# A change to a kernel

A Trainium2 kernel in Tile. Each change is traced through the code before it is run; then its result is given, and at the end why.

## The inputs

From the reference program:

~~~python
D_MODEL = 2048
BATCH = 1
SEQ = 128
DEPTH = 1
DEC_BATCH = 1
DEC_SEQ = 256
PAST_LEN = 128
GRID_W = 64
CHUNK = 128
EPS = 1e-6
M_HEADS = 4
M_DK = 256
M_DV = 256
M_WIDTH = M_HEADS * M_DV
R_HEADS = 8
R_DK = 128
R_DV = 128
R_WIDTH = R_HEADS * R_DV
ROPE_BASE = 10000.0
ROPE_FREQS = R_DK // 4
S_HEADS = 16
S_P = 64
S_GROUPS = 2
S_N = 128
S_WIDTH = S_HEADS * S_P
CONV_W = 4
CONV_CH = S_WIDTH + 2 * S_GROUPS * S_N
D_FF = 4 * D_MODEL
N_BRANCH = 3
IN_SIZES = (M_HEADS * M_DK, M_HEADS * M_DK, M_WIDTH, M_WIDTH, 2 * M_HEADS, 2 * M_HEADS,
            R_HEADS * R_DK, R_HEADS * R_DK, R_WIDTH, R_WIDTH,
            S_WIDTH, CONV_CH, 2 * S_HEADS,
            N_BRANCH * D_MODEL)
IN_COLS = sum(IN_SIZES)
kernel_name = "hybrid_mlstm_retnet_ssd_diffusion_step"
_first_inputs = setup_inputs
_narrow_inputs = setup_inputs
~~~

The reference program's inputs, by name, type and shape:

~~~text
x_prompt: float32 [1, 128, 2048]
x_sample: float32 [1, 256, 2048]
c: float32 [1, 2048]
state_mlstm_C: float32 [1, 1, 2, 4, 256, 256]
state_mlstm_n: float32 [1, 1, 2, 4, 256]
state_mlstm_m: float32 [1, 1, 2, 4]
state_ret: float32 [1, 1, 2, 8, 128, 128]
state_ssd: float32 [1, 1, 2, 16, 64, 128]
c_ctx: float32 [2048]
w_mod: float32 [1, 2048, 12288]
b_mod: float32 [1, 12288]
norm_mix_g: float32 [1, 2048]
norm_mlp_g: float32 [1, 2048]
w_in: float32 [1, 2048, 16944]
m_igate_b: float32 [1, 2, 4]
m_fgate_b: float32 [1, 2, 4]
m_norm_g: float32 [1, 1024]
r_decay: float32 [1, 2, 8]
r_norm_g: float32 [1, 1024]
s_conv_w: float32 [1, 4, 1536]
s_conv_b: float32 [1, 1536]
s_dt_bias: float32 [1, 2, 16]
s_a_log: float32 [1, 2, 16]
s_d: float32 [1, 16]
s_norm_g: float32 [1, 1024]
w_br_m: float32 [1, 1024, 2048]
w_br_r: float32 [1, 1024, 2048]
w_br_s: float32 [1, 1024, 2048]
w_out: float32 [1, 2048, 2048]
w_ff1: float32 [1, 2048, 8192]
w_ff2: float32 [1, 8192, 2048]
final_norm_g: float32 [2048]
~~~

## The kernel

This version passes the check below. Parts that the changes do not touch are left out, as marked.

~~~python
from collections import deque
from contextlib import ExitStack
import concourse.bass as bass
import concourse.tile as tile
from concourse import mybir
from concourse._compat import with_exitstack
F32 = mybir.dt.float32
F32R = mybir.dt.float32r
AF = mybir.ActivationFunctionType
ALU = mybir.AluOpType
PSUM = bass.MemoryType.PSUM
DRAM = bass.MemoryType.DRAM
D = 2048
T = 384
KT = D // 128
DFF = 8192
EPS = 1e-6
MQ, MK, MV, MO, MI = 0, 1024, 2048, 3072, 4096
RQ, RK, RV, RG = 4112, 5136, 6160, 7184
SZ, SX, SDT, GL = 8208, 9232, 10768, 10800
GRP = ((0, 0, 128), (1, 128, 384))
CW = {}
CWID = 0
for _n, _s in (("ident", 128), ("wkp", 2), ("sel2", 2), ("mm", 1), ("dm", 1), ("dmm", 1), ("sgn", 1), ("eps", 2),
               ("triU", 128), ("triL", 128), ("relF", 128), ("relB", 128), ("bigF", 128), ("bigB", 128),
               ("pqF", 128), ("pqB", 128), ("cosq", 128), ("sinq", 128), ("cosk", 128), ("sink", 128), ("ones", 128)):
    CW[_n] = (CWID, _s)
    CWID += _s
CW0 = CW["triU"][0]
class Block:
# ... lines 31 to 36 stand in the diff
                norm_mlp_g, w_in, m_igate_b, m_fgate_b, m_norm_g, r_decay, r_norm_g, s_conv_w, s_conv_b,
                s_dt_bias, s_a_log, s_d, s_norm_g, w_br_m, w_br_r, w_br_s, w_out, w_ff1, w_ff2,
                final_norm_g, y_prompt, y_sample, new_C, new_n, new_m, new_ret, new_ssd):
    nc = tc.nc
    act, dve, pool, pe, sp = nc.scalar, nc.vector, nc.gpsimd, nc.tensor, nc.sync
    RAWB, SPB = 6, 3
    class Pool:
        def __init__(self, name, side="left", space=None):
            self.st = ExitStack()
            kw = {"space": space} if space is not None else {"side": side, "reuse_waits": "tile"}
            self.p = self.st.enter_context(tc.tile_pool(name=name, bufs=1, **kw))
        def __call__(self, shape, name, bufs=1, tag=None, dt=F32):
            return self.p.tile(shape, dt, name=name, tag=tag or name, bufs=bufs)
        def close(self):
            self.st.close()
    psum = Pool("psum", space=PSUM)
    dram = Pool("dram", space=DRAM)
    cst = Pool("cst")
    strm = Pool("strm")
# ... lines 56 to 62 stand in the diff
        return strm([128, 1024], "raw", bufs=RAWB)
    def r3(ap, a):
        return ap.rearrange("p (a b) -> p a b", a=a)
    def rnd(out, in_, **kw):
        act.activation(out=out, in_=in_, func=AF.Copy, **kw)
    def tt(eng, out, a, b, op):
        eng.tensor_tensor(out=out, in0=a, in1=b, op=op)
    def bcast(ap, axis, n):
        u = ap.unsqueeze(axis)
        s = list(u.shape)
        s[axis] = n
        return u.to_broadcast(s)
    def mm(out, l, r, start=True, stop=True):
        pe.matmul(out, l, r, start=start, stop=stop)
    def tp(out, in_):
        n = in_.shape[0]
        pe.transpose(out, in_, ident[0:n, 0:n])
    raw_list, unit_list = [], []
    raws, splits, done = {}, {}, set()
    pos = {"raw": 0, "split": 0, "used": 0}
# ... lines 83 to 92 stand in the diff
            unit_list.append((blk, len(raw_list) - 1, k0, uk))
            tune["due"] += tune["rate"]
            if mods and tune["due"] >= 1:
                m = mods.popleft()
                tune["due"] -= 3 if m[2] == 7 else 1
                raw_list.append((mod_src(*m), 2))
                unit_list.append((Block("M", m, None, KT), len(raw_list) - 1, 0, 1))
    def raw_done(i):
        done.add(i)
        while pos["used"] in done:
            done.discard(pos["used"])
            pos["used"] += 1
    def emit_raws():
        while pos["raw"] < min(len(raw_list), pos["used"] + RAWB):
            src, nk = raw_list[pos["raw"]]
            t = raw_tile()
            sp.dma_start(out=r3(t, nk), in_=src)
            raws[pos["raw"]] = t
            pos["raw"] += 1
    def emit_splits(n):
        while pos["split"] < min(n, len(unit_list)):
            i = pos["split"]
            blk, ri, k0, uk = unit_list[i]
# ... lines 116 to 119 left out
            if blk.kind != "M":
                s = raws.pop(ri)
                hi = strm([128, 1024], "whi", bufs=SPB, dt=F32R)
                lo = strm([128, 1024], "wlo", bufs=SPB, dt=F32R)
                rnd(hi, s)
                tt(dve, lo, s, hi.bitcast(F32), ALU.subtract)
                splits[i] = (r3(hi, uk), r3(lo, uk))
                raw_done(ri)
            pos["split"] += 1
    def flush_evac():
        for b in pend_evac:
            b.evac(b.ps)
            b.ps = None
            if b.post:
                b.post()
        pend_evac.clear()
    def later(n, fn):
        delayed.append([n, fn])
    def run_delayed(everything=False):
        cur = delayed[:]
        delayed.clear()
        for e in cur:
            e[0] -= 1
            if e[0] <= 0 or everything:
                e[1]()
            else:
                delayed.append(e)
    def bg_steps(n):
        while n and bg:
            try:
                next(bg[0])
                n -= 1
            except StopIteration:
                bg.popleft()
# ... lines 154 to 202 stand in the diff
    def K(n):
        o, s = CW[n]
        return cp[:, o:o + s]
    ident, ones = K("ident"), K("ones")
    start = Pool("start", "right")
    xt = start([128, 3, D], "xt")
    xsrc = [x_prompt[0], x_sample[0, 0:128], x_sample[0, 128:256]]
    crow = start([32, 128], "crow")
    vr1 = start([64, 128], "vr1")
    def rows(v):
        return v.rearrange("(a b) -> a b", b=128)
    sp.dma_start(out=crow[0:16], in_=rows(c_ctx))
    sp.dma_start(out=crow[16:32], in_=rows(c[0]))
    sp.dma_start(out=cp[:, 0:CW0], in_=cpack[:, 0:CW0])
    for i in range(3):
        sp.dma_start(out=xt[:, i], in_=xsrc[i])
    for o, v in ((0, norm_mix_g[0]), (16, norm_mlp_g[0]), (32, b_mod[0, 0:D]), (48, b_mod[0, D:2 * D])):
        sp.dma_start(out=vr1[o:o + 16], in_=rows(v))
# ... lines 221 to 231 left out
    def load_later(dst, src):
        later_loads.append(lambda: sp.dma_start(out=dst, in_=src))
    cs = cst([128, KT, 32], "cs")
    pool.memset(cs, 0.0)
    zero = cs[0:1].bitcast(mybir.dt.bfloat16)[:, :, 32:64]
    zcol = cs[0:1].bitcast(mybir.dt.bfloat16).rearrange("p k (m e) -> p (k m) e", e=8)[:, :, 4]
    pt = bank()
    tp(pt[:, 0:32], crow)
    for v in range(2):
        act.activation(out=cs[:, :, v], in_=pt[:, 16 * v:16 * v + 16], func=AF.Silu)
    pt = bank()
    tp(pt[:, 0:64], vr1)
# ... lines 244 to 246 left out
    dve.tensor_scalar(out=b_sc, in0=b_sc, scalar1=1.0, scalar2=None, op0=ALU.add)
# ... lines 248 to 251 left out
    def take_vectors(vr2, vr3):
        p = bank()
        tp(p[:, 0:84], vr2)
        tp(p[:, 84:100], vr3)
        dve.tensor_copy(out=vec[:, 64:164], in_=p[:, 0:100])
    scr_mod = dram([2, 2, D], "scr_mod")
    macc = cst([128, 2, 512], "macc")
    dq = deque()
    def mod_src(m, q, r):
        o = m * D + 512 * q
        return w_mod[0, 256 * r:256 * r + 256, o:o + 512].rearrange("(k p) f -> p k f", p=128)
    def mod_init(m, q):
        o = m * D + 512 * q
        for v in range(2):
            sp.dma_start(out=macc[0:1, v], in_=b_mod[0:1, o:o + 512])
# ... lines 267 to 270 left out
    def mod_tile(m, q, r, t, ri):
        t = r3(t, 2)
        def op(kk, v):
            dve.scalar_tensor_tensor(out=macc[:, v], in0=t[:, kk], scalar=cs[:, 2 * r + kk, v:v + 1], in1=macc[:, v],
                                     op0=ALU.mult, op1=ALU.add)
        def last():
            op(1, 1)
            raw_done(ri)
        dq.extend((lambda: op(0, 0), lambda: op(0, 1), lambda: op(1, 0), last))
        if r == 7:
            dq.extend((None, lambda: mod_end(m, q)))
    def mod_end(m, q):
        p = bank()
        if m in (3, 4):
            for j in range(4):
                for v in range(2):
                    mm(p[:, 2 * j + v:2 * j + v + 1], macc[:, v, 128 * j:128 * j + 128], ones[:, 0:1])
            kk = slice(4 * q, 4 * q + 4)
            pv = r3(p[:, 0:8], 4)
            if m == 3:
                dve.tensor_copy(out=shF[:, kk], in_=pv)
            else:
                dve.scalar_tensor_tensor(out=scF[:, kk], in0=pv, scalar=1.0, in1=bcast(gmlp[:, kk], 2, 2),
                                         op0=ALU.add, op1=ALU.mult)
        else:
            for v in range(2):
                mm(p[32 * v:32 * v + 32], ones[:, 0:32], macc[:, v])
            row = macc[0:64, 0]
            act.copy(out=row, in_=p[0:64])
            for v in range(2):
                later(1, lambda v=v: sp.dma_start(out=scr_mod[0 if m == 2 else 1, v:v + 1, 512 * q:512 * q + 512],
# ... lines 302 to 316 left out
    for i in range(3):
        act.activation(out=junk[:, D * i:D * i + D], in_=xt[:, i], func=AF.Square, accum_out=ss[:, i:i + 1])
    act.activation(out=rst, in_=ss, func=AF.Sqrt, scale=1.0 / D, bias=K("eps")[:, 0:1])
    dve.reciprocal(out=rst, in_=rst)
    scA, shA, scF, shF = (cst([128, KT, 2], n) for n in ("scA", "shA", "scF", "shF"))
# ... lines 322 to 328 left out
    for g, (k0, n) in enumerate(groups):
        seq = [("m", (g, m, hf), w_mod[0, 1024 * hf:1024 * hf + D // n, m * D + 128 * k0:m * D + 128 * k0 + 128 * n], KT // n)
               for m in (1, 0) for hf in range(n)]
        ws = [("w", (g, u), w_in[0, 128 * k0:128 * k0 + 128 * n, GL + D + 1024 // n * u:GL + D + 1024 // n * u + 1024 // n], n)
              for u in range(2 * n)]
        todo.extend(seq + ws if n == 1 else seq[0:2] + ws[0:2] + seq[2:4] + ws[2:4])
    def st_pump():
        while todo and held[todo[0][0]] < (4 if todo[0][0] == "m" else RAWB):
            kind, key, src, nk = todo.popleft()
            held[kind] += 1
            t = start([128, 2048], "mraw", bufs=4) if kind == "m" else raw_tile()
            sp.dma_start(out=r3(t, nk), in_=src.rearrange("(k p) f -> p k f", p=128))
            (mraw if kind == "m" else wraw)[key] = r3(t, nk)
    def st_scale(g):
        k0, n = groups[g]
        xi = xt[:, :, 128 * k0:128 * k0 + 128 * n]
        tt(pool, xi, xi, bcast(rst, 2, 128 * n), ALU.mult)
    def st_gemv(g, m):
# ... lines 347 to 349 left out
        if m == 1:
            mps[g] = bank("gemv")
        o = 0 if m else 128 * n
        for hf in range(n):
            t = mraw.pop((g, m, hf))
            nk = KT // n
            for kk in range(nk):
                k = nk * hf + kk
                q = k % 4
                mm(mps[g][32 * q:32 * q + 32, o:o + 128 * n], cs[:, k], t[:, kk], k < 4, k >= 12)
            held["m"] -= 1
        if m == 0:
            p = mps.pop(g)
            mps[g] = macc[:, g % 2, 0:256 * n]
            act.copy(out=mps[g], in_=p[:, 0:256 * n])
# ... lines 365 to 367 left out
    def st_vec(g):
        if g >= NG:
            return
        k0, n = groups[g]
        r = mps.pop(g)
        p = bank()
        for j in range(2 * n):
            mm(p[:, 2 * j:2 * j + 2], r[:, 128 * j:128 * j + 128], K("sel2"))
        kk = slice(k0, k0 + n)
        tt(dve, scA[:, kk], r3(p[:, 0:2 * n], n), bcast(b_sc[:, kk], 2, 2), ALU.add)
        tt(dve, scA[:, kk], scA[:, kk], bcast(gmix[:, kk], 2, 2), ALU.mult)
        tt(dve, shA[:, kk], r3(p[:, 2 * n:4 * n], n), bcast(b_sh[:, kk], 2, 2), ALU.add)
    def st_build(g):
        if g >= NG:
            return
        k0, n = groups[g]
        for k in range(k0, k0 + n):
            p = bank()
            for c_ in range(3):
                tp(p[:, 128 * c_:128 * c_ + 128], xt[:, c_, 128 * k:128 * k + 128])
            t = start([128, T], "ht", bufs=2)
            for v, a, b in GRP:
                if k % 2:
                    act.activation(out=t[:, a:b], in_=p[:, a:b], func=AF.Identity, scale=scA[:, k, v:v + 1],
                                   bias=shA[:, k, v:v + 1])
                else:
                    dve.tensor_scalar(out=t[:, a:b], in0=p[:, a:b], scalar1=scA[:, k, v:v + 1],
                                      scalar2=shA[:, k, v:v + 1], op0=ALU.mult, op1=ALU.add)
            rnd(hhi[:, k], t)
            tt(dve, hlo[:, k], t, hhi[:, k].bitcast(F32), ALU.subtract)
    def st_split(i):
# ... lines 399 to 403 left out
        s_ = wraw.pop((g, u))
        hi = strm([128, n, w], "whi", bufs=SPB, dt=F32R)
        lo = strm([128, n, w], "wlo", bufs=SPB, dt=F32R)
        rnd(hi, s_)
        tt(dve, lo, s_, hi.bitcast(F32), ALU.subtract)
        wsp[i] = (hi, lo)
        held["w"] -= 1
        st_pump()
    def st_half(i, half):
        g, u = units[i]
        k0, n = groups[g]
        if half:
            st_split(i + 2)
        wh, wl = wsp[i]
        nc_ = 8 // n
        for c_ in range(nc_ // 2 * half, nc_ // 2 * half + nc_ // 2):
            p = gbank()[:, 0:T]
            q = slice(128 * c_, 128 * c_ + 128)
            for kk in range(n):
                k = k0 + kk
                mm(p, wh[:, kk, q], hhi[:, k], kk == 0, False)
                mm(p, wh[:, kk, q], hlo[:, k], False, False)
                mm(p, wl[:, kk, q], hhi[:, k], False, kk == n - 1)
            a = acc[:, nc_ * u + c_]
            if g == 0:
                act.copy(out=a, in_=p)
            elif n == 1 and c_ % 2:
                t = start([128, T], "at", bufs=2)
                act.copy(out=t, in_=p)
                tt(pool, a, a, t, ALU.add)
            else:
                tt(dve, a, a, p, ALU.add)
# ... lines 436 to 438 left out
    def g_prep(hf):
# ... lines 440 to 444 left out
        for lo_, n, w, o in ((0, 4, 4, 0), (16, 2, 16, 16)):
# ... lines 446 to 448 left out
            rnd(dh, src)
            tt(dve, dl, src, dh.bitcast(F32), ALU.subtract)
        gates_w.append((gh, gl_))
# ... lines 452 to 465 left out
    for g, (k0, n) in enumerate(groups):
# ... lines 467 to 496 left out
    gps = gbank()
    for k in range(KT):
        gh, gl_ = gates_w[k // 8]
        mm(gps[:, 0:T], gh[:, k % 8], hhi[:, k], k == 0, False)
        mm(gps[:, 0:T], gh[:, k % 8], hlo[:, k], False, False)
        mm(gps[:, 0:T], gl_[:, k % 8], hhi[:, k], False, k == KT - 1)
    for r_ in range(2):
        t = raws[r_] = raw_tile()
        sp.dma_start(out=r3(t, 4), in_=w_in[0, 512 * r_:512 * r_ + 512, MQ:MQ + 256].rearrange("(k p) f -> p k f", p=128))
    pos["raw"] = 2
    for j in range(4):
        sp.dma_start(out=scr_g[KT + 4 * j:KT + 4 * j + 4].rearrange("k p t -> p k t"), in_=acc[:, 4 * j:4 * j + 4])
    start.close()
    gt = Pool("gt", "right")
    ypm = Pool("ypm", "right")
    Pm = P["m"] = Pool("pm", "right")
# ... lines 513 to 517 left out
    def gates():
        z = Pm([128, T], "z", bufs=2, tag="W")
        act.activation(out=z, in_=gps[:, 0:T], func=AF.Identity, bias=biasv)
# ... lines 521 to 525 left out
        dve.tensor_scalar(out=zp, in0=z, scalar1=K("sgn"), scalar2=0.0, op0=ALU.mult, op1=ALU.max)
        act.activation(out=u, in_=az, func=AF.Exp, scale=-1.0)
        act.activation(out=alog, in_=alog, func=AF.Exp)
        yield
        dve.tensor_scalar(out=p, in0=u, scalar1=2.0, scalar2=None, op0=ALU.add)
        dve.reciprocal(out=p, in_=p)
# ... lines 532 to 534 left out
        yield
        for n in (15, 13, 11, 9, 7, 5, 3):
            dve.scalar_tensor_tensor(out=p, in0=p, scalar=1.0 / n, in1=s2, op0=ALU.add, op1=ALU.mult)
            if n == 9:
                yield
        dve.scalar_tensor_tensor(out=p, in0=p, scalar=1.0, in1=s, op0=ALU.add, op1=ALU.mult)
# ... lines 541 to 543 left out
        act.copy(out=sh, in_=spl[64:128])
# ... lines 545 to 555 left out
        for c_ in range(3):
# ... lines 557 to 561 left out
        for c_ in range(3):
# ... lines 563 to 565 left out
        act.copy(out=CS, in_=cp_[0:64, 0:T])
# ... lines 567 to 570 left out
        for c_ in range(3):
# ... lines 572 to 607 left out
        sp.dma_start(out=scr[0], in_=TT)
        sp.dma_start(out=scr[1], in_=E)
        sp.dma_start(out=scr[2], in_=CS)
        sp.dma_start(out=scr3, in_=e3[:, 0:3])
# ... lines 612 to 638 left out
        sp.dma_start(out=asc, in_=scr3.partition_broadcast(128))
# ... lines 640 to 680 left out
        for c_ in range(3):
# ... lines 682 to 685 left out
        act.copy(out=ktok[:, 2], in_=b1[:, 0:256])
        yield
        sT = bank()
        for c_ in range(3):
# ... lines 690 to 735 left out
        for c_ in range(3):
# ... lines 737 to 762 left out
        dve.reciprocal(out=sq[:, 0:3], in_=sq[:, 0:3])
# ... lines 764 to 780 left out
    mods.extend((m, q, r) for m, q in quarters for r in range(8))
    mod_begin()
    tune.update(rate=0.6, pops=3)
# ... lines 784 to 790 left out
        p_ = bank()
# ... lines 792 to 804 left out
    for h in range(4):
        strip(W, MO + 256 * h, KT, h_op, m_evac_o(h), pre=drain if h == 3 else None, post=m_end if h == 3 else None)
# ... lines 807 to 810 left out
    def s_conv(j):
        def f(ps):
            Ps = P["s"]
            acs = []
            for i in range(2):
# ... lines 816 to 822 left out
                act.activation(out=ac, in_=xp[:, 0:387], func=AF.Identity, scale=convw[:, 0, ct:ct + 1],
                               bias=convb[:, ct:ct + 1])
# ... lines 825 to 841 left out
    def s_scan(g):
# ... lines 843 to 879 left out
        def outs(c_):
# ... lines 881 to 888 left out
            if c_:
                for d in range(2):
# ... lines 891 to 894 left out
                    tt(pool, yo, yo, t, ALU.add)
        h0 = Ps([128, 2, 4, 128], "h0", tag="ys_")
        hT = Ps([128, 2, 2, 512], "hT")
        for d in range(2):
            for j in range(4):
                hh = 8 * g + 2 * j
                sp.dma_start(out=h0[:, d, j], in_=state_ssd[0, 0, d, hh:hh + 2].rearrange("h p n -> (h p) n"))
# ... lines 902 to 905 left out
        for c_ in range(3):
            q = slice(128 * c_, 128 * c_ + 128)
            p_ = bank()
            for j in range(4):
                tp(p_[:, 128 * j:128 * j + 128], xc[g][:, j, q])
            act.copy(out=xtok[:, c_], in_=p_)
        yield
        p_ = bank()
        cb = bank()
        for c_ in range(3):
            q = slice(128 * c_, 128 * c_ + 128)
            tp(p_[:, q], BT[:, q])
            mm(cb[:, q], BT[:, q], CT[:, q])
        dve.tensor_copy(out=btok, in_=r3(p_[:, 0:T], 3))
        cbm = Ps([128, 2, T], "cbm")
        for d, tri in ((0, "triU"), (1, "triL")):
            tt(dve, r3(cbm[:, d], 3), r3(cb[:, 0:T], 3), bcast(K(tri), 1, 3), ALU.mult)
        yield
        for d in range(2):
            p_ = bank()
            for j in range(4):
                tp(p_[:, 128 * j:128 * j + 128], h0[:, d, j])
            act.copy(out=hT[:, d, 0], in_=p_)
        xws = []
        for a in range(2):
            for d in range(2):
                xw = Ps([128, 512], "xw", bufs=4, tag="t2")
                tt(pool, r3(xw, 8), r3(xtok[:, a * (1 + d)], 8), bcast(wdt[:, a * (1 + d), hd[d]], 2, 64), ALU.mult)
                xws.append(xw)
        yield
        for d in range(2):
            p_ = bank()
            for j in range(4):
                mm(p_[:, 128 * j:128 * j + 128], xws[d][:, 128 * j:128 * j + 128], btok[:, 0])
            so = Ps([128, 4, 128], "so", bufs=4, tag="t2")
            act.copy(out=so, in_=r3(p_, 4))
            for j in range(4):
                hh = 8 * g + 2 * j
                later(1, lambda d=d, j=j, hh=hh, so=so: sp.dma_start(
                    out=new_ssd[0, 0, d, hh:hh + 2].rearrange("h p n -> (h p) n"), in_=so[:, j]))
        pipe(0)
        yield
        for d in range(2):
            p_ = bank()
            mm(p_, btok[:, 1 + d], xws[2 + d])
            tt(pool, r3(hT[:, d, 1], 8), r3(hT[:, d, 0], 8), bcast(asc[:, hd[d], 1 + d], 2, 64), ALU.mult)
            tt(dve, hT[:, d, 1], hT[:, d, 1], p_, ALU.add)
        pipe(1)
        yield
        ys = Ps([128, 3, 512], "ys_")
        for n in range(2, 8):
            pipe(n)
            yield
        for j in range(4):
            p_ = bank()
            i = 4 * g + j
            for c_ in range(3):
                tp(p_[:, 128 * c_:128 * c_ + 128], ys[:, c_, 128 * j:128 * j + 128])
            act.copy(out=y_s[:, i], in_=p_[:, 0:T])
            if j % 2:
                yield
    def s_evac_z(j):
        def f(ps):
# ... lines 969 to 972 left out
            for i in range(2):
# ... lines 974 to 978 left out
                act.activation(out=sqs if ct == 0 else s2, in_=y_s[:, ct], func=AF.Square)
                if ct:
                    tt(pool, sqs, sqs, s2, ALU.add)
                pool.tensor_scalar(out=y_s[:, ct], in0=y_s[:, ct], scalar1=gs[:, ct:ct + 1], scalar2=None, op0=ALU.mult)
        return f
    def s_end():
        p_ = bank()
        mm(p_[:, 0:T], ones, SS["sqs"])
        run_delayed(True)
        P["s"].close()
        P["hl"] = Pool("hl", "right")
        Rs = P["Rs"] = P["hl"]([128, T], "Rs")
        act.activation(out=Rs, in_=p_[:, 0:T], func=AF.Sqrt, scale=1.0 / 1024, bias=K("eps")[:, 0:1])
        dve.reciprocal(out=Rs, in_=Rs)
        P["yhi"] = P["hl"]([128, 8, T], "yhi", dt=F32R)
        P["ylo"] = [None] * 8
        P["r"] = Pool("pr", "right")
        r_begin()
        yield
    tune["rate"] = 0.0
    strip(W, SX + 1024, KT, h_op, s_conv(4))
    strip(W, SX + 1280, KT, h_op, s_conv(5))
    for j in range(4):
        strip(W, SX + 256 * j, KT, h_op, s_conv(j))
    ahead = set((1, j) for j in range(8))
    def gate_ahead(b, j, pool_, tag):
        def f(ps):
            for i in range(2):
                sg = P[pool_]([128, T], "ga_", bufs=2, tag=tag)
                act.activation(out=sg, in_=ps[i][:, 0:T], func=AF.Sigmoid)
                later(1, lambda i=i, sg=sg: sp.dma_start(out=scr_g[b * KT + 2 * j + i], in_=sg))
        ahead.add((b, j))
        strip(W, GL + b * D + 256 * j, KT, h_op, f)
    tune.update(rate=0.25, pops=2)
    for j in range(4):
        gate_ahead(0, j, "s", "ac")
    for j in range(4):
        strip(W, SZ + 256 * j, KT, h_op, s_evac_z(j), pre=drain if j == 3 else None, post=(lambda: bg.append(s_end())) if j == 3 else None)
    RR = {}
    def r_begin():
# ... lines 1019 to 1022 left out
        for d in range(2):
            act.activation(out=RR["wk"][:, 8 * d:8 * d + 8], in_=lg[:, 8 * d:8 * d + 8], func=AF.Exp,
                           scale=K("wkp")[:, d:d + 1])
        act.activation(out=RR["g128"], in_=lg, func=AF.Exp, scale=128.0)
    def r_tok(ps):
        return [ps[0][:, 0:256], ps[0][:, 256:512], ps[1][:, 0:256]]
    def r_evac_qk(p, which):
        def f(ps):
# ... lines 1031 to 1033 left out
            act.activation(out=t[:, 0], in_=src[0], func=AF.Copy, scale=1.0 if which == "q" else 128.0 ** -0.5)
            for c_ in (1, 2):
                cos, sin = (K(n + which)[:, 64 * c_ - 64:64 * c_] for n in ("cos", "sin"))
                t1, t2 = Pr([128, 4, 64], "rt1"), Pr([128, 4, 64], "rt2")
                s4 = src[c_].rearrange("p (a b) -> p a b", b=64)
                tt(dve, t1, s4, bcast(cos, 1, 4), ALU.mult)
                tt(dve, t2, s4, bcast(sin, 1, 4), ALU.mult)
                o4 = t[:, c_].rearrange("p (h x b) -> p h x b", h=2, x=2)
                t1v, t2v = (x.rearrange("p (h x) b -> p h x b", x=2) for x in (t1, t2))
                tt(pool, o4[:, :, 0], t1v[:, :, 0], t2v[:, :, 1], ALU.subtract)
                tt(pool, o4[:, :, 1], t1v[:, :, 1], t2v[:, :, 0], ALU.add)
            heads.setdefault(p, {})[which] = t
        return f
    def r_evac_v(p):
        def f(ps):
            t = P["r"]([128, 3, 256], "vtok", bufs=2)
            src = r_tok(ps)
            for c_ in range(3):
                act.copy(out=t[:, c_], in_=src[c_])
            heads[p]["v"] = t
            bg.append(r_scan(p))
        return f
    def r_scan(p):
        Pr = P["r"]
        Hd = heads.pop(p)
        qt, kt, v = Hd["q"], Hd["k"], Hd["v"]
        s0 = Pr([128, 2, 2, 128], "s0")
        for hh in range(2):
            for d in range(2):
                sp.dma_start(out=s0[:, hh, d], in_=state_ret[0, 0, d, 2 * p + hh])
        o = Pr([128, 2, T], "o")
        rs = Pr([128, 8], "rs")
        for hh in range(2):
            h = 2 * p + hh
            hs = slice(128 * hh, 128 * hh + 128)
            Dm, e2 = Pr([128, 128], "Dm"), Pr([128, 128], "e2", tag="PT")
            act.activation(out=Dm, in_=K("relF"), func=AF.Exp, scale=lg[:, h:h + 1])
            act.activation(out=e2, in_=K("relB"), func=AF.Exp, scale=lg[:, 8 + h:9 + h])
            tt(pool, Dm, Dm, K("triU"), ALU.mult)
            tt(pool, e2, e2, K("triL"), ALU.mult)
            tt(pool, Dm, Dm, e2, ALU.add)
            wq = Pr([128, 2, 128], "wq")
            for d, n in ((0, "pqF"), (1, "pqB")):
                act.activation(out=wq[:, d], in_=K(n), func=AF.Exp, scale=lg[:, 8 * d + h:8 * d + h + 1])
            qT, kT = Pr([128, T], "qT"), Pr([128, T], "kT")
            for src, dst in ((qt, qT), (kt, kT)):
                p_ = bank()
                for c_ in range(3):
                    tp(p_[:, 128 * c_:128 * c_ + 128], src[:, c_, hs])
                act.copy(out=dst, in_=p_[:, 0:T])
            yield
            sT = bank()
            for c_ in range(3):
                q = slice(128 * c_, 128 * c_ + 128)
                mm(sT[:, q], kT[:, q], qT[:, q])
# ... lines 1089 to 1093 left out
            u = bank()
            vw = Pr([128, 2, 2, 128], "vw")
            for d in range(2):
                for a, c_ in ((0, 0), (1, 1 + d)):
                    act.activation(out=vw[:, d, a], in_=v[:, c_, hs], func=AF.Copy,
                                   scale=RR["wk"][:, 8 * d + h:8 * d + h + 1])
            yield
            for d in range(2):
                for a, c_ in ((0, 0), (1, 1 + d)):
                    i = 2 * a + d
                    mm(u[:, 128 * i:128 * i + 128], kt[:, c_, hs], vw[:, d, a])
            so = Pr([128, 2, 128], "so", bufs=2)
            act.copy(out=so, in_=r3(u[:, 0:256], 2))
            s1 = Pr([128, 2, 128], "s1")
            for d in range(2):
                later(1, lambda d=d, so=so, h=h: sp.dma_start(out=new_ret[0, 0, d, h], in_=so[:, d]))
                dve.scalar_tensor_tensor(out=s1[:, d], in0=s0[:, hh, d], scalar=RR["g128"][:, 8 * d + h:8 * d + h + 1],
                                         in1=u[:, 256 + 128 * d:384 + 128 * d], op0=ALU.mult, op1=ALU.add)
            yield
            op = bank()
            for c_ in range(3):
                q = slice(128 * c_, 128 * c_ + 128)
                mm(op[:, q], PT[:, q], v[:, c_, hs], True, c_ == 0)
                if c_:
                    for d in range(2):
                        S = s0[:, hh, d] if c_ == 1 + d else s1[:, d]
                        mm(op[:, q], qs[:, d, 128 * c_ - 128:128 * c_], S, False, d == 1)
            act.copy(out=o[:, hh], in_=op[:, 0:T])
            yield
# ... lines 1123 to 1125 left out
            dve.tensor_reduce(out=rh, in_=r3(jk, 3), axis=mybir.AxisListType.X, op=ALU.add)
            act.activation(out=rh, in_=rh, func=AF.Sqrt, scale=1.0 / 128, bias=K("eps")[:, 0:1])
            dve.reciprocal(out=rh, in_=rh)
            tt(pool, r3(o[:, hh], 3), r3(o[:, hh], 3), bcast(rh, 2, 128), ALU.mult)
        yield
        yield
        for hh in range(2):
            i = 2 * p + hh
            p_ = bank()
            for c_ in range(3):
                tp(p_[:, 128 * c_:128 * c_ + 128], o[:, hh, 128 * c_:128 * c_ + 128])
            RR[i] = P["hl"]([128, T], "y_r", tag="ylo%d" % i)
            act.activation(out=RR[i], in_=p_[:, 0:T], func=AF.Copy, scale=gr[:, i:i + 1])
        yield
    def y_split(i, src):
        rnd(P["yhi"][:, i], src)
        if P["ylo"][i] is None:
            P["ylo"][i] = P["hl"]([128, T], "ylo%d" % i, dt=F32R)
        tt(dve, P["ylo"][i], src, P["yhi"][:, i].bitcast(F32), ALU.subtract)
# ... lines 1145 to 1152 left out
    def r_end():
        run_delayed(True)
        P["r"].close()
        P["g"] = Pool("pg", "right")
# ... lines 1157 to 1159 left out
    tune.update(rate=0.25, pops=2)
    for p in range(4):
        strip(W, RQ + 256 * p, KT, h_op, r_evac_qk(p, "q"), "B2")
        strip(W, RK + 256 * p, KT, h_op, r_evac_qk(p, "k"), "B2")
        strip(W, RV + 256 * p, KT, h_op, r_evac_v(p), "B2")
    for p in range(4):
        strip(W, RG + 256 * p, KT, h_op, r_evac_g(p), pre=drain if p == 3 else None, post=r_end if p == 3 else None)
# ... lines 1167 to 1170 left out
    def g_load(n):
        if n < len(seq) and seq[n] in ahead:
# ... lines 1173 to 1175 left out
            sp.dma_start(out=sg, in_=scr_g[o:o + 2].rearrange("k p t -> p k t"))
# ... lines 1177 to 1182 left out
    def b_evac(n):
        def f(ps):
            b, j = seq[n]
            mg, sg = P["mg"], GG.pop(n)
            for i in range(2):
# ... lines 1188 to 1192 left out
                else:
                    tt(dve, sg[:, i], ps[i][:, 0:T], sg[:, i], ALU.mult)
                    tt(pool, mg[:, k], mg[:, k], sg[:, i], ALU.add)
            g_load(n + 2)
        return f
    def load_branch(src):
        def g():
            for i in range(0, 8, 2):
                y_split(i, src[:, i])
                y_split(i + 1, src[:, i + 1])
                if i < 6:
                    yield
        drain()
        bg.append(g())
        bg_steps(1)
    def mh_begin():
        hp.close()
        P["mh"] = Pool("mh", "left")
# ... lines 1211 to 1213 left out
            mg_split(k)
    def mg_split(k):
        rnd(P["mhi"][:, k], P["mg"][:, k])
        tt(dve, P["mlo"][:, k], P["mg"][:, k], P["mhi"][:, k].bitcast(F32), ALU.subtract)
    def merged_end():
        mg_split(14)
        mg_split(15)
        P["g"].close()
        P["hl"].close()
        P["ys"].close()
        ypm.close()
        gt.close()
        x2_begin()
    tune.update(rate=0.6, pops=3)
    after = {7: lambda: load_branch(y_m), 15: lambda: load_branch(P["y_s"]), 23: merged_end}
    for n, (b, j) in enumerate(seq):
        if (b, j) not in ahead:
# ... lines 1231 to 1237 stand in the diff
        for i in range(3):
            sp.dma_start(out=x2[:, i], in_=xsrc[i])
        P["o"] = Pool("po", "right")
        ga = P["ga"] = P["o"]([128, 2, D], "ga")
        for v in range(2):
            sp.dma_start(out=ga[:, v], in_=scr_mod[0, v].partition_broadcast(128))
        P["sso"] = P["o"]([128, 3, 4], "sso")
        P["r2"] = P["o"]([128, 3], "r2")
        dve.memset(P["r2"], 1.0)
        P["xa"] = P["o"]([128, KT, T], "xa")
    def m_op(k):
        return P["mhi"][:, k], P["mlo"][:, k]
    def o_evac(n):
# ... lines 1251 to 1314 stand in the diff
        return P["h2i"][:, k], P["h2l"][:, k]
    def a_op(k):
        return P["ahi"][:, k], P["alo"][:, k]
    def f1_evac(j):
        def f(ps):
            for i in range(2):
                k = 2 * j + i
                t = P["f"]([128, T], "tr", bufs=2, tag="t2")
                act.activation(out=t, in_=ps[i][:, 0:T], func=AF.Relu)
                tt(pool, t, t, t, ALU.mult)
                rnd(P["ahi"][:, k], t)
                tt(dve, P["alo"][:, k], t, P["ahi"][:, k].bitcast(F32), ALU.subtract)
        return f
    def f2_evac(fc, n):
# ... lines 1329 to 1345 stand in the diff
        P["fg"] = P["e"]([128, D], "fg")
        sp.dma_start(out=P["fg"], in_=final_norm_g.partition_broadcast(128))
    def gf_load():
        print("mods left", len(mods), len(dq))
        while dq:
            pop_mods(1)
        run_delayed(True)
        for v in range(2):
# ... lines 1354 to 1380 stand in the diff
    P["x"].close()
    strm.close()
    cst.close()
    dram.close()
    psum.close()
_INS = ["x_prompt", "x_sample", "c", "state_mlstm_C", "state_mlstm_n", "state_mlstm_m", "state_ret", "state_ssd",
        "c_ctx", "w_mod", "b_mod", "norm_mix_g", "norm_mlp_g", "w_in", "m_igate_b", "m_fgate_b", "m_norm_g",
        "r_decay", "r_norm_g", "s_conv_w", "s_conv_b", "s_dt_bias", "s_a_log", "s_d", "s_norm_g", "w_br_m",
        "w_br_r", "w_br_s", "w_out", "w_ff1", "w_ff2", "final_norm_g"]
_OUTS = [((1, 128, 2048), "float32"), ((1, 256, 2048), "float32"), ((1, 1, 2, 4, 256, 256), "float32"),
         ((1, 1, 2, 4, 256), "float32"), ((1, 1, 2, 4), "float32"), ((1, 1, 2, 8, 128, 128), "float32"),
         ((1, 1, 2, 16, 64, 128), "float32")]
def _constants():
    import numpy as np
    f = np.float32
    cp = np.zeros((128, CWID), f)
    def put(n, v):
# ... lines 1398 to 1400 left out
    put("ident", j == i)
# ... lines 1402 to 1409 left out
    put("ones", 1.0)
# ... lines 1411 to 1421 left out
    put("mm", (p < 64) & (r < 4))
# ... lines 1423 to 1426 left out
    put("eps", EPS)
    return cp
def kernel(**inputs):
# ... lines 1430 to 1436 left out
    for name in ["cpack"] + _INS:
        a = _constants() if name == "cpack" else _np.ascontiguousarray(inputs[name])
        arrays[f"in_{name}_dram"] = a
        args.append(nc.dram_tensor(f"in_{name}_dram", a.shape, _mybir.dt.from_np(a.dtype), kind="ExternalInput").ap())
    for i, (shape, dtype) in enumerate(_OUTS):
        dt = _mybir.dt.from_np(_np.dtype(dtype))
        args.append(nc.dram_tensor(f"out_{i}_dram", shape, dt, kind="ExternalOutput").ap())
# ... lines 1444 to 1448 left out
~~~

## The check

Each version is built for the chip and then run in the instruction-level simulator with its race detector on. The run must end, and the outputs must be finite and agree with the reference within bounds. A version can fail by a data race, a semaphore race, a deadlock, NaN or inf, wrong values, a read of memory that it has not written, or a refusal by the build. The simulator fills memory that was never written with NaN and refuses most reads of bytes that still belong to an earlier tile. Tile gives a tile its slot at its first write; tiles of one tag take their slots in the order in which the code first writes them, while other ready work may be reordered; a deadlock over slots is found when the kernel is built.

## Change 1, to the kernel above

~~~diff
--- before.py
+++ after.py
@@ -31,6 +31,7 @@
     def __init__(self, kind, operand, evac, kt, post=None, pre=None, sync=False):
         self.kind, self.operand, self.evac, self.kt = kind, operand, evac, kt
         self.post, self.pre, self.sync, self.ps, self.pops = post, pre, sync, None, 0
+        self.work, self.hold = [], 0
 @with_exitstack
 def hybrid_step(ctx: ExitStack, tc: tile.TileContext, cpack, x_prompt, x_sample, c, state_mlstm_C,
                 state_mlstm_n, state_mlstm_m, state_ret, state_ssd, c_ctx, w_mod, b_mod, norm_mix_g,
@@ -56,7 +57,7 @@
     hp = Pool("hp")
     P = {}
     def bank(name="sb"):
-        return psum([128, 512], name, bufs=3, tag="s")
+        return psum([128, 512], name, bufs=4, tag="s")
     def gbank(name="gb"):
         return psum([128, 512], name, bufs=4, tag="g")
     def raw_tile():
@@ -83,10 +84,10 @@
     pend_evac, bg, delayed = [], deque(), []
     tune = {"bg": 1, "rate": 0.0, "due": 0.0, "pops": 3}
     mods = deque()
-    def strip(w, c0, kt, operand, evac, kind="A", row0=0, post=None, pre=None, sync=False):
+    def strip(w, c0, kt, operand, evac, kind="A", row0=0, post=None, pre=None, sync=False, hold=0):
         uk, ncol = (2, 512) if kind == "B5" else (4, 256)
         blk = Block(kind, operand, evac, kt, post, pre, sync)
-        blk.pops = tune["pops"]
+        blk.pops, blk.hold = tune["pops"], hold
         for k0 in range(0, kt, uk):
             a = row0 + k0 * 128
             raw_list.append((w[a:a + uk * 128, c0:c0 + ncol].rearrange("(k p) f -> p k f", p=128), uk))
@@ -154,49 +155,58 @@
     def drain():
         while bg:
             bg_steps(1)
+    def products(blk):
+        n = blk.kt - 1
+        if blk.kind == "A":
+            for k, wh, wl in blk.work:
+                ah, al = blk.operand(k)
+                for cc in range(2):
+                    o, q = blk.ps[cc][:, 0:T], slice(128 * cc, 128 * cc + 128)
+                    mm(o, wh[:, q], ah, k == 0, False)
+                    mm(o, wh[:, q], al, False, False)
+                    mm(o, wl[:, q], ah, False, k == n)
+        elif blk.kind == "B2":
+            for k, wh, wl in blk.work:
+                ah, al = blk.operand(k)
+                for t in range(3):
+                    o, q = blk.ps[t // 2][:, 256 * (t % 2):256 * (t % 2) + 256], slice(128 * t, 128 * t + 128)
+                    mm(o, ah[:, q], wh, k == 0 and t == 2, False)
+                    mm(o, ah[:, q], wl, False, False)
+                    mm(o, al[:, q], wh, False, k == n and t > 0)
+        else:
+            for t in range(3):
+                o, q = blk.ps[t], slice(128 * t, 128 * t + 128)
+                for k, wh, wl in blk.work:
+                    ah, al = blk.operand(k)
+                    mm(o, ah[:, q], wh, k == 0, False)
+                    mm(o, ah[:, q], wl, False, False)
+                    mm(o, al[:, q], wh, False, k == n)
     def run_units():
         for i, (blk, ri, k0, uk) in enumerate(unit_list):
+            if k0 == 0 and blk.sync:
+                flush_evac()
             emit_splits(i + SPB)
             emit_raws()
             run_delayed()
-            if k0 == 0 and blk.sync:
-                flush_evac()
             if k0 == 0 and blk.pre:
                 blk.pre()
             if blk.kind == "M":
                 mod_tile(*blk.operand, raws.pop(ri), ri)
                 continue
-            else:
-                wh, wl = splits.pop(i)
-                if k0 == 0:
-                    blk.ps = [gbank(), gbank()] + ([bank()] if blk.kind == "B5" else [])
-                    if blk.kind == "B2":
-                        mm(blk.ps[0], zcol, zero, True, False)
-                for kk in range(uk):
-                    k = k0 + kk
-                    ah, al = blk.operand(k)
-                    first, last = k == 0, k == blk.kt - 1
-                    if blk.kind == "A":
-                        for cc in range(2):
-                            o, cs_ = blk.ps[cc][:, 0:T], slice(128 * cc, 128 * cc + 128)
-                            mm(o, wh[:, kk, cs_], ah, first, False)
-                            mm(o, wh[:, kk, cs_], al, False, False)
-                            mm(o, wl[:, kk, cs_], ah, False, last)
-                    else:
-                        for t_ in range(3):
-                            ts_ = slice(128 * t_, 128 * t_ + 128)
-                            if blk.kind == "B5":
-                                o, st = blk.ps[t_], first
-                            else:
-                                o = blk.ps[t_ // 2][:, 256 * (t_ % 2):256 * (t_ % 2) + 256]
-                                st = first and t_ == 2
-                            mm(o, ah[:, ts_], wh[:, kk], st, False)
-                            mm(o, ah[:, ts_], wl[:, kk], False, False)
-                            mm(o, al[:, ts_], wh[:, kk], False, last and (t_ > 0 or blk.kind == "B5"))
+            wh, wl = splits.pop(i)
+            end = k0 + uk == blk.kt
+            if k0 == 0:
+                blk.ps = [gbank(), gbank()] + ([bank()] if blk.kind == "B5" else [])
+                if blk.kind == "B2":
+                    mm(blk.ps[0], zcol, zero, True, False)
+            blk.work.extend((k0 + kk, wh[:, kk], wl[:, kk]) for kk in range(uk))
+            if end or not blk.hold or k0 + blk.hold * uk < blk.kt:
+                products(blk)
+                blk.work = []
             bg_steps(tune["bg"])
             pop_mods(blk.pops)
             flush_evac()
-            if k0 + uk == blk.kt:
+            if end:
                 pend_evac.append(blk)
         flush_evac()
     cp = cst([128, CWID], "cp")
@@ -1231,7 +1241,7 @@
             strip(W, GL + b * D + 256 * j, KT, h_op, g_evac(n), post=mh_begin if n == 23 else None)
         strip((w_br_m, w_br_r, w_br_s)[b][0], 256 * j, 8, y_op, b_evac(n), post=after.get(n))
     print("mods left", len(mods))
-    tune.update(rate=0.4, pops=3)
+    tune.update(rate=0.5, pops=3)
     def x2_begin():
         P["x"] = Pool("px", "right")
         x2 = P["x2"] = P["x"]([128, 3, D], "x2")
@@ -1251,64 +1261,91 @@
         def f(ps):
             x2, ga = P["x2"], P["ga"]
             q = slice(512 * n, 512 * n + 512)
-            if n == 3:
-                act.activation(out=P["r2"], in_=P["r2"], func=AF.Sqrt)
             for i in range(3):
                 t = P["o"]([128, 512], "to", bufs=3)
                 tt(dve, t, ps[i], ga[:, min(i, 1), q], ALU.mult)
-                tt(dve if n == 3 else pool, x2[:, i, q], x2[:, i, q], t, ALU.add)
+                tt(pool, x2[:, i, q], x2[:, i, q], t, ALU.add)
                 act.activation(out=t, in_=x2[:, i, q], func=AF.Square, accum_out=P["sso"][:, i, n:n + 1])
-            if n < 3:
-                bg.append(x2_turn(n))
+            bg.append(x2_turn(n))
         return f
-    def turn(k):
-        p_ = bank()
-        for i in range(3):
-            tp(p_[:, 128 * i:128 * i + 128], P["x2"][:, i, 128 * k:128 * k + 128])
+    def turn(k, p):
         for v, a, b in GRP:
-            act.activation(out=P["xa"][:, k, a:b], in_=p_[:, a:b], func=AF.Copy, scale=scF[:, k, v:v + 1])
+            act.activation(out=P["xa"][:, k, a:b], in_=p[:, a:b], func=AF.Copy, scale=scF[:, k, v:v + 1])
     def x2_turn(n):
         for k in range(4 * n, 4 * n + 4):
             yield
-            turn(k)
-    def norm2():
-        drain()
-        o, x2, r = P["o"], P["x2"], P["r2"]
-        dve.tensor_reduce(out=r, in_=P["sso"], axis=mybir.AxisListType.X, op=ALU.add)
-        act.activation(out=r, in_=r, func=AF.Sqrt, scale=1.0 / D, bias=K("eps")[:, 0:1])
-        dve.reciprocal(out=r, in_=r)
+            p = bank()
+            for i in range(3):
+                tp(p[:, 128 * i:128 * i + 128], P["x2"][:, i, 128 * k:128 * k + 128])
+            turn(k, p)
+    def o_last(ps):
+        x2, ga, o, r = P["x2"], P["ga"], P["o"], P["r2"]
+        q = slice(1536, D)
+        act.activation(out=r, in_=r, func=AF.Sqrt)
+        tb = [gbank(), gbank(), bank(), bank()]
+        rbp = bank()
         dg = o([128, 3, 128], "dg2")
-        for i in range(3):
-            dve.tensor_scalar(out=dg[:, i], in0=ident, scalar1=r[:, i:i + 1], scalar2=None, op0=ALU.mult)
-        for k in (12, 13):
-            turn(k)
-        p_ = bank()
-        mm(p_[:, 0:T], ones, dg.rearrange("p a b -> p (a b)"))
+        def close_tokens(i):
+            t = o([128, 512], "to", bufs=3)
+            tt(dve, t, ps[i], ga[:, min(i, 1), q], ALU.mult)
+            tt(dve, x2[:, i, q], x2[:, i, q], t, ALU.add)
+            act.activation(out=t, in_=x2[:, i, q], func=AF.Square, accum_out=P["sso"][:, i, 3:4])
+            for j in range(4):
+                tp(tb[j][:, 128 * i:128 * i + 128], x2[:, i, 1536 + 128 * j:1664 + 128 * j])
+        def scale_tokens(i):
+            c_ = r[:, i:i + 1]
+            dve.tensor_reduce(out=c_, in_=P["sso"][:, i], axis=mybir.AxisListType.X, op=ALU.add)
+            act.activation(out=c_, in_=c_, func=AF.Sqrt, scale=1.0 / D, bias=K("eps")[:, 0:1])
+            dve.reciprocal(out=c_, in_=c_)
+            dve.tensor_scalar(out=dg[:, i], in0=ident, scalar1=c_, scalar2=None, op0=ALU.mult)
+            mm(rbp[:, 128 * i:128 * i + 128], ones, dg[:, i])
+        close_tokens(0)
+        close_tokens(1)
+        scale_tokens(0)
+        close_tokens(2)
+        scale_tokens(1)
+        scale_tokens(2)
         rb = o([128, T], "rb")
-        dve.tensor_copy(out=rb, in_=p_[:, 0:T])
         P["mh"].close()
         P["h2"] = Pool("h2", "left")
         hi = P["h2i"] = P["h2"]([128, KT, T], "h2i", dt=F32R)
         lo = P["h2l"] = P["h2"]([128, KT, T], "h2l", dt=F32R)
         xa = P["xa"]
-        for k in range(KT):
-            tt(pool if k % 2 else dve, xa[:, k], xa[:, k], rb, ALU.mult)
-            for v, a, b in GRP:
-                act.activation(out=hi[:, k, a:b], in_=xa[:, k, a:b], func=AF.Identity, bias=shF[:, k, v:v + 1])
-                dve.scalar_tensor_tensor(out=lo[:, k, a:b], in0=xa[:, k, a:b], scalar=shF[:, k, v:v + 1],
-                                         in1=hi[:, k, a:b].bitcast(F32), op0=ALU.add, op1=ALU.subtract)
-            if k < 2:
-                turn(14 + k)
-        o.close()
-        P["f"] = Pool("pf", "right")
-        P["gf"] = P["f"]([128, 2, D], "gf")
-        P["ahi"] = P["f"]([128, KT, T], "ahi", dt=F32R)
-        P["alo"] = P["f"]([128, KT, T], "alo", dt=F32R)
-        P["ssf"] = P["f"]([128, 3, 4], "ssf")
-        P["rf"] = P["f"]([128, 3], "rf")
-        dve.memset(P["rf"], 1.0)
+        def make(ks):
+            for k in ks:
+                if k % 2:
+                    tt(pool, xa[:, k], xa[:, k], rb, ALU.mult)
+                else:
+                    tt(dve, xa[:, k], xa[:, k], rbp[:, 0:T], ALU.mult)
+                if k == 0:
+                    act.copy(out=rb, in_=rbp[:, 0:T])
+                for v, a, b in GRP:
+                    act.activation(out=hi[:, k, a:b], in_=xa[:, k, a:b], func=AF.Identity, bias=shF[:, k, v:v + 1])
+                    dve.scalar_tensor_tensor(out=lo[:, k, a:b], in0=xa[:, k, a:b], scalar=shF[:, k, v:v + 1],
+                                             in1=hi[:, k, a:b].bitcast(F32), op0=ALU.add, op1=ALU.subtract)
+        def rest():
+            for j in range(4):
+                turn(12 + j, tb[j])
+            make(range(6, 10))
+            yield
+            make(range(10, 14))
+            yield
+            make(range(14, 16))
+            o.close()
+            P["f"] = Pool("pf", "right")
+            P["gf"] = P["f"]([128, 2, D], "gf")
+            P["ahi"] = P["f"]([128, KT, T], "ahi", dt=F32R)
+            P["alo"] = P["f"]([128, KT, T], "alo", dt=F32R)
+            P["ssf"] = P["f"]([128, 3, 4], "ssf")
+            P["rf"] = P["f"]([128, 3], "rf")
+            dve.memset(P["rf"], 1.0)
+            yield
+        make(range(6))
+        bg.append(rest())
     for n in range(4):
-        strip(w_out[0], 512 * n, KT, m_op, o_evac(n), "B5", post=norm2 if n == 3 else None)
+        if n == 3:
+            tune["rate"] = 0.0
+        strip(w_out[0], 512 * n, KT, m_op, o_last if n == 3 else o_evac(n), "B5")
     print("mods left", len(mods))
     tune.update(rate=1.0, pops=5)
     def h2_op(k):
@@ -1329,17 +1366,34 @@
         def f(ps):
             x2 = P["x2"]
             q = slice(512 * n, 512 * n + 512)
-            if fc == 3 and n == 3:
-                act.activation(out=P["rf"], in_=P["rf"], func=AF.Sqrt)
             for i in range(3):
                 t = P["f"]([128, 512], "t2", bufs=2)
                 tt(dve, t, ps[i], P["gf"][:, min(i, 1), q], ALU.mult)
-                tt(dve if fc == 3 and n == 3 else pool, x2[:, i, q], x2[:, i, q], t, ALU.add)
+                tt(pool, x2[:, i, q], x2[:, i, q], t, ALU.add)
                 if fc == 3:
                     act.activation(out=t, in_=x2[:, i, q], func=AF.Square, accum_out=P["ssf"][:, i, n:n + 1])
-                    if n < 3:
-                        tt(pool, x2[:, i, q], x2[:, i, q], P["fg"][:, q], ALU.mult)
+                    tt(pool, x2[:, i, q], x2[:, i, q], P["fg"][:, q], ALU.mult)
         return f
+    def f2_last(ps):
+        x2, r = P["x2"], P["rf"]
+        q = slice(1536, D)
+        dst = [y_prompt[0], y_sample[0, 0:128], y_sample[0, 128:256]]
+        act.activation(out=r, in_=r, func=AF.Sqrt)
+        for i in range(3):
+            c_ = r[:, i:i + 1]
+            t = P["f"]([128, 512], "t2", bufs=2)
+            tt(dve, t, ps[i], P["gf"][:, min(i, 1), q], ALU.mult)
+            tt(dve, x2[:, i, q], x2[:, i, q], t, ALU.add)
+            act.activation(out=t, in_=x2[:, i, q], func=AF.Square, accum_out=P["ssf"][:, i, 3:4])
+            dve.tensor_reduce(out=c_, in_=P["ssf"][:, i], axis=mybir.AxisListType.X, op=ALU.add)
+            act.activation(out=c_, in_=c_, func=AF.Sqrt, scale=1.0 / D, bias=K("eps")[:, 0:1])
+            dve.reciprocal(out=c_, in_=c_)
+            rnd(x2[:, i, 0:1024], x2[:, i, 0:1024], scale=c_)
+            dve.tensor_scalar(out=x2[:, i, 1024:1536], in0=x2[:, i, 1024:1536], scalar1=c_, scalar2=None, op0=ALU.mult)
+            dve.scalar_tensor_tensor(out=x2[:, i, q], in0=x2[:, i, q], scalar=c_, in1=P["fg"][:, q],
+                                     op0=ALU.mult, op1=ALU.mult)
+            for a, b in ((0, 1024), (1024, D)):
+                sp.dma_start(out=dst[i][:, a:b], in_=x2[:, i, a:b])
     def h2_end():
         P["h2"].close()
         P["e"] = Pool("pe", "left")
@@ -1354,27 +1408,15 @@
             sp.dma_start(out=P["gf"][:, v], in_=scr_mod[1, v].partition_broadcast(128))
     for fc in range(4):
         for j in range(8):
+            tune.update(rate=1.0 if j else 0.0, pops=5 if j else 0)
             strip(w_ff1[0], 2048 * fc + 256 * j, KT, h2_op, f1_evac(j), sync=fc == 0 and j == 0,
-                  pre=gf_load if fc == 0 and j == 7 else None, post=h2_end if fc == 3 and j == 7 else None)
+                  post=h2_end if fc == 3 and j == 7 else None)
         for n in range(4):
-            strip(w_ff2[0], 512 * n, KT, a_op, f2_evac(fc, n), "B5", row0=2048 * fc)
+            end = fc == 3 and n == 3
+            strip(w_ff2[0], 512 * n, KT, a_op, f2_last if end else f2_evac(fc, n), "B5", row0=2048 * fc, hold=3 if end else 0,
+                  pre=gf_load if fc == 0 and n == 0 else None)
     print("mods left", len(mods))
     run_units()
-    x2, r = P["x2"], P["rf"]
-    dve.tensor_reduce(out=r, in_=P["ssf"], axis=mybir.AxisListType.X, op=ALU.add)
-    act.activation(out=r, in_=r, func=AF.Sqrt, scale=1.0 / D, bias=K("eps")[:, 0:1])
-    dve.reciprocal(out=r, in_=r)
-    dst = [y_prompt[0], y_sample[0, 0:128], y_sample[0, 128:256]]
-    for i in (1, 0, 2):
-        if i == 1:
-            rnd(x2[:, i, 0:1536], x2[:, i, 0:1536], scale=r[:, i:i + 1])
-        else:
-            dve.tensor_scalar(out=x2[:, i, 0:1536], in0=x2[:, i, 0:1536], scalar1=r[:, i:i + 1], scalar2=None, op0=ALU.mult)
-        dve.scalar_tensor_tensor(out=x2[:, i, 1536:D], in0=x2[:, i, 1536:D], scalar=r[:, i:i + 1], in1=P["fg"][:, 1536:D],
-                                 op0=ALU.mult, op1=ALU.mult)
-    for i in (0, 1, 2):
-        for a, b in ((0, 1536), (1536, D)):
-            sp.dma_start(out=dst[i][:, a:b], in_=x2[:, i, a:b])
     run_delayed(True)
     P["e"].close()
     P["f"].close()
~~~

### Trace

1. Diff, in order.
   - `Block` gains `work` and `hold`.
   - `bank()` (PSUM tag "s") goes from 3 to 4 bufs.
   - `strip` takes `hold`.
   - `run_units` moves the sync flush ahead of `emit_splits` and issues matmuls through `products`.
   - The w_out rate goes from 0.4 to 0.5, and to 0.0 for n == 3.
   - `o_evac` loses its n == 3 cases; `turn` takes a bank.
   - `norm2` (with its `drain()`) becomes `o_last` plus the generator `rest`, using `tb`, `rbp`, `dg2`, `rb`, h2i/h2l.
   - `f2_last` replaces the tail of `f2_evac` and the code after `run_units`.
   - ff1 j = 0 gets rate 0 and pops 0; `gf_load` moves to ff2 n = 0; the last ff2 strip gets hold=3.

2. PSUM space. Tag "s" takes 4 banks and "g" takes 4, each [128, 512] fp32, or 2 KiB. That makes 8 banks, exactly the per-partition count in the Trainium skill's PSUM page. Every printed PSUM tile comes from `bank` or `gbank`, so it fits.

3. `products`, flags.
   - Kind A: start at k == 0 on the first of three, stop at k == n on `wl`, as before.
   - Kind B2: `zcol` opens ps[0], t == 2 opens ps[1], stop needs t > 0, as before.
   - Kind B5: t is now outermost. Each t has its own bank, so reordering leaves every accumulation group whole.
   - `blk.work.extend(...)` evaluates its generator at once, so the tiles are bound correctly.

4. hold=3: does it keep more split tiles than whi/wlo have (SPB = 3)?
   - kt = 16, uk = 2. The condition `k0 + 6 < 16` issues k0 = 0, 2, 4, 6, 8 at once; 10 and 12 are held; 14 is `end`.
   - Call the last unit L-1. At L-3 (k0 = 10), `emit_splits(L)` first-writes the split for L-1, which takes the slot of L-4 (k0 = 8), whose products are already issued.
   - Units L-3, L-2 and L-1 then occupy three slots and no later split exists. The hold is exactly full, with no cyclic wait.

5. `o_last` timing and banks. n == 3 appends to `pend_evac` at its last unit. The next A unit is ff1 j = 0 with sync, so `flush_evac()` runs `o_last` before that block's `gbank()`.
   - g: ps[0], ps[1], tb[0], tb[1]. The n = 2 pair was released by `o_evac(2)` at the end of n = 3 unit 0.
   - s: ps[2], tb[2], tb[3], rbp. Earlier x2_turn and mod_end banks already have their readers issued.
   - ff1 j = 0 takes the two g slots of ps[0] and ps[1], whose reads are in `close_tokens(0)` and `close_tokens(1)`. j = 1 needs tb[0] and tb[1], read by `turn(12 + j, tb[j])` in the first step of `rest`, after unit 0 of j = 0. They are issued in time.

6. Could a `mod_end` want an s bank before `rest` frees one? n == 3 has rate 0 and pops 3 over 8 units, 24 pops, which empty a short dq. j = 0 has rate 0 and pops 0. `due` stays below 1 after each step while mods exist, because each rate is at most 1, so rate 0 emits no M unit. `rest` finishes with the banks during j = 0.

7. Removed `drain()`: is x2_turn(2) finished by `o_last`? It enters bg at the end of n = 3 unit 0, leaving units 1 to 7, seven steps. The generator yields before each k, so next 1 does nothing, nexts 2 to 4 do k = 8, 9, 10, and next 5 does k = 11 and ends. Five of seven steps are used. xa[:, 0..11] is written, bg is empty, and `rest` is first in the deque.

8. h2 production against use in ff1 j = 0 (uk = 4).
   - Unit 0 reads k 0..3: `make(range(6))` is done in `o_last`.
   - Unit 1 reads 4..7: step 1 made 6..9, after all four turns 12..15.
   - Unit 2 reads 8..11: step 2 made 10..13.
   - Unit 3 reads 12..15: step 3 made 14, 15, then closed o and opened f.
   - `f1_evac(0)` first uses P["f"] at the end of j = 1 unit 0, after step 3. Every reader follows its writer.

9. `make` operands. The even-k DVE multiply has xa in SBUF and rbp in PSUM, one PSUM tensor, which is legal. Odd k on GpSimd reads `rb` in SBUF, and `rb` is written at k == 0 before k = 1 reads it. No GpSimd operand is in PSUM.

10. rbp and tb are filled by several start=True writes in one bank. The Trainium skill's PSUM page says such a start clears bits, not data, over the bank. Each column range is one complete product or transpose with nothing accumulated later, so the values survive. rbp[:, t] = sum over partitions of ident * r = r[t], as before.

11. Statistics. sso columns 0..2 come from o_evac(0..2), column 3 from `close_tokens`. `scale_tokens(i)` follows `close_tokens(i)` each time: order 0, 1, s0, 2, s1, s2. r2 is memset before the warming Sqrt. "to" has 3 bufs for three tiles.

12. Pools. mh closes after all m_op products are issued; h2 then opens on the left. On the right, o closes before f opens above x. Sizes match the old ones.

13. Modulation budget, with 16 quarters of 8 tiles, each quarter costing 10. Lines 784-790 and the `quarters` order are left out; assuming 16 mLSTM strips, the accrual is 64·0.6 + 32·0.25 + 64·0.25 + 96·0.6 = 120.
   - w_out now adds 24·0.5 = 12 (was 12.8), total 132.
   - ff1 j = 1..7 adds 28, total 160. Before, j = 0..6 counted before `gf_load` at j = 7, also 28, total 160.8.
   - The last tile is emitted once accrual reaches 157 + 1 = 158, so 160 suffices. Twelve quarters need 118, reached before w_out. If m = 5 comes last, shF and scF are ready for `o_last`.

14. `gf_load` as `pre` of ff2 n = 0 empties dq, flushes delayed stores, then loads gf. The first gf read is `f2_evac(0, 0)`, later. For fc = 0 the f1 evacuations do not touch gf.

15. `f2_last` runs in the closing `flush_evac()`. ssf columns 0..2 and the fg-scaled quarters 0..2 were issued by f2_evac(3, 0..2), the latest at n = 3 unit 0. Columns 0:1024 are scaled on ScalarE, 1024:1536 on VectorE, and 1536:2048 with fg. The two DMAs per token block cover 0:2048 once. P["e"] and P["f"] close afterwards.

16. The moved sync flush: splits i and i+1 were already emitted by unit i-1, and only i+2 now follows `o_last`. It needs nothing from a later instruction, so no cycle forms.

17. Weighing. No fault was found. The riskiest accesses are the eight banks, closed by `turn(12 + j, tb[j])` in the first step of `rest`, and the undrained xa reads, closed by five steps needed out of seven. The remaining doubt lies in the modulation count, which partly rests on left-out lines. The forecast is a pass.

Verdict before the run: it passes the check (chance of passing: 86 in 100).

### Result

The version passed the check.

## Why change 1 passed

A near version produced NaN or inf:

~~~text
NonfiniteError: scr_mod_107 has 65536 nan elements, 25%
~~~

From that version to this one:

~~~diff
--- before.py
+++ after.py
@@ -1411,8 +1411,9 @@
             tune.update(rate=1.0 if j else 0.0, pops=5 if j else 0)
             strip(w_ff1[0], 2048 * fc + 256 * j, KT, h2_op, f1_evac(j), sync=fc == 0 and j == 0,
-                  pre=gf_load if fc == 0 and j == 7 else None, post=h2_end if fc == 3 and j == 7 else None)
+                  post=h2_end if fc == 3 and j == 7 else None)
         for n in range(4):
             end = fc == 3 and n == 3
-            strip(w_ff2[0], 512 * n, KT, a_op, f2_last if end else f2_evac(fc, n), "B5", row0=2048 * fc, hold=3 if end else 0)
+            strip(w_ff2[0], 512 * n, KT, a_op, f2_last if end else f2_evac(fc, n), "B5", row0=2048 * fc, hold=3 if end else 0,
+                  pre=gf_load if fc == 0 and n == 0 else None)
     print("mods left", len(mods))
     run_units()
~~~

The place closest to breaking is the modulation budget. Each quarter costs 10, because `tune["due"] -= 3 if m[2] == 7 else 1`. The last of 128 tiles therefore needs an accrual of 157 + 1 = 158. With sixteen strips assumed at rate 0.6 before the SSD part (some of those lines are left out), accrual is 120 before w_out. It gains 12 from three w_out strips at 0.5, and 28 from ff1 j = 1 to 7, giving 160. The last tile is queued during j = 7. `pre=gf_load if fc == 0 and n == 0 else None` then drains `dq`, runs `mod_end`, flushes the delayed stores and only afterwards reads `scr_mod[1, v]`.

The near version differs only in running `gf_load` at j == 7. There accrual is 120 + 12 + 24 = 156, so the last tiles are not yet queued and the final `mod_end` has not run. The message fits: a broadcast row is 128 × 2048 = 262144 elements, and 65536 is 25%, or 512 columns, one quarter never stored. The rule comes from the code and the message: `while dq` drains only tiles already reached by `run_units`, and the unwritten part of `scr_mod` reads as NaN here.

Of the eight banks, the four of `tb` are freed by `turn(12 + j, tb[j])`, the three of `ps` by the reads in `close_tokens`, and `rbp` by its last read in `make`, at k = 14.

On a chip. No chip run of this version is shown, and a pass in the simulator leaves that open.

The trace in hindsight. Step 13 decided it: its 160 against 158 holds on recount, and the near version's 156 falls below the same threshold. Step 14 gives the order of drain, flush and load. Step 13 rested on left-out lines, namely the sixteen-strip assumption and the order of `quarters`. The near message supports both: exactly one quarter of a `scr_mod` row was missing at j == 7. Step 6 guessed "a short dq". Step 13 never asked what the budget would be with `gf_load` left at j == 7, though it computed the old 160.8. The pass settles the doubts over the eight banks, the removed `drain()` and the hold of three splits, in the simulator.

To carry over. When a rate that spreads background work is lowered or zeroed for some strips, recount how much is queued before the consumer that drains and reads its result, since a drain of `dq` cannot cover tiles not yet reached.
